# Retuned emission timing for the opening norms, the last head's tail and reload, and the output phase's mixing

A Trainium2 kernel in Tile, reviewed for correctness before it was run.

## The reference

~~~python
import jax, jax.numpy as jnp
from jax import lax
import numpy as np
D_MODEL = 1024
BATCH = 1
SEQ = 1024
DEPTH = 2
DEC_BATCH = 8
DEC_SEQ = 1
PAST_LEN = 8192
PAGE_SIZE = 128
N_MIXERS = 2
EXPAND = 2
D_INNER = EXPAND * D_MODEL
A_EXPAND_RATIO = 128
A_HEADS = D_MODEL // A_EXPAND_RATIO
A_DK = A_EXPAND_RATIO
A_DV = D_INNER // A_HEADS
A_CHUNK = 64
B_CHUNK = 128
B_GROUPS = 8
B_DG = D_INNER // B_GROUPS
PLE_DIM = 256
N_A = (DEPTH + 1) // 2
N_B = DEPTH // 2
EPS = 1e-6
kernel_name = "hgrn2_chunkmlp_hybrid_step"
def rmsnorm(x, g):
    xf = x.astype(jnp.float32)
    y = xf * lax.rsqrt(jnp.mean(xf * xf, axis=-1, keepdims=True) + EPS)
    return (y * g.astype(jnp.float32)).astype(x.dtype)
def layernorm(x, g, b):
    xf = x.astype(jnp.float32)
    mu = jnp.mean(xf, axis=-1, keepdims=True)
    xc = xf - mu
    y = xc * lax.rsqrt(jnp.mean(xc * xc, axis=-1, keepdims=True) + EPS)
    return (y * g.astype(jnp.float32) + b.astype(jnp.float32)).astype(x.dtype)
def hgrn2_chunkwise(q, k, v, logf, s0):
    B, L = q.shape[0], q.shape[1]
    c = min(A_CHUNK, L)
    n = -(-L // c)
    pad = n * c - L
    def prep(a):
        a = jnp.pad(a.astype(jnp.float32), ((0, 0), (0, pad), (0, 0), (0, 0)))
        return a.reshape(B, n, c, a.shape[2], a.shape[3]).swapaxes(0, 1)
    qc, kc, vc, gc = prep(q), prep(k), prep(v), prep(logf)
    causal = jnp.tril(jnp.ones((c, c), dtype=bool))[None, :, :, None, None]
    def step(S, inp):
        qb, kb, vb, gb = inp
        b = jnp.cumsum(gb, axis=1)
        o_inter = jnp.einsum('bthk,bhkv->bthv', qb * jnp.exp(b), S)
        diff = jnp.where(causal, b[:, :, None] - b[:, None, :], -jnp.inf)
        att = jnp.einsum('bthk,bshk,btshk->btsh', qb, kb, jnp.exp(diff))
        o = o_inter + jnp.einsum('btsh,bshv->bthv', att, vb)
        b_last = b[:, -1]
        k_dec = kb * jnp.exp(b_last[:, None] - b)
        S = jnp.exp(b_last)[..., None] * S + jnp.einsum('bshk,bshv->bhkv', k_dec, vb)
        return S, o
    S, o = lax.scan(step, s0.astype(jnp.float32), (qc, kc, vc, gc))
    o = o.swapaxes(0, 1).reshape(B, n * c, q.shape[2], v.shape[3])[:, :L]
    return o, S
def hgrn2_mixer(h, s0, w_in, lb, g_norm, w_out):
    B, L, _ = h.shape
    proj = h @ w_in
    q, f, i, z = jnp.split(proj, [D_MODEL, 2 * D_MODEL, 2 * D_MODEL + D_INNER], axis=-1)
    q = jax.nn.silu(q).reshape(B, L, A_HEADS, A_DK)
    lbh = lb.astype(jnp.float32).reshape(A_HEADS, A_DK)
    fpre = f.astype(jnp.float32).reshape(B, L, A_HEADS, A_DK)
    logf = jnp.logaddexp(jnp.log(lbh), jnp.log1p(-lbh) + jax.nn.log_sigmoid(fpre))
    k = -jnp.expm1(logf)
    v = i.reshape(B, L, A_HEADS, A_DV)
    o, S = hgrn2_chunkwise(q, k, v, logf, s0)
    o = rmsnorm(o, g_norm).reshape(B, L, D_INNER).astype(h.dtype)
    return (o * jax.nn.silu(z)) @ w_out, S
def chunk_mlp_mixer(h, w_in, ln_g, ln_b, w_sp, b_sp, w_out):
    B, L, _ = h.shape
    proj = h @ w_in
    u, v, z = jnp.split(proj, 3, axis=-1)
    u = jax.nn.gelu(u)
    v = layernorm(jax.nn.gelu(v), ln_g, ln_b)
    c = B_CHUNK
    n = -(-L // c)
    pad = n * c - L
    vc = jnp.pad(v, ((0, 0), (0, pad), (0, 0))).reshape(B, n, c, B_GROUPS, B_DG)
    w = jnp.where(jnp.tril(jnp.ones((c, c), dtype=bool))[None], w_sp, 0.0)
    s = jnp.einsum('gts,bnsgd->bntgd', w, vc) + b_sp.T[None, None, :, :, None]
    s = s.reshape(B, n * c, D_INNER)[:, :L]
    y = (u * s * jax.nn.silu(z)) @ w_out
    v_tail = v[:, ((L - 1) // c) * c:]
    return y, v_tail
def trunk(x, p, s_hgrn, lbs, norm_mix, w_in_a, gnorm_a, w_out_a, w_in_b, ln_v_g, ln_v_b,
          w_spatial, b_spatial, w_out_b, norm_ple, w_ple_gate, w_ple_proj, norm_final):
    h = x
    new_s, new_v = [], []
    for i in range(DEPTH):
        j = i // N_MIXERS
        hn = rmsnorm(h, norm_mix[i])
        if i % N_MIXERS == 0:
            y, S = hgrn2_mixer(hn, s_hgrn[j], w_in_a[j], lbs[j], gnorm_a[j], w_out_a[j])
            new_s.append(S)
        else:
            y, vt = chunk_mlp_mixer(hn, w_in_b[j], ln_v_g[j], ln_v_b[j], w_spatial[j], b_spatial[j], w_out_b[j])
            new_v.append(vt)
        h = h + y
        gate = jax.nn.sigmoid(rmsnorm(h, norm_ple[i]) @ w_ple_gate[i])
        h = h + gate * (p[i] @ w_ple_proj[i])
    return rmsnorm(h, norm_final), jnp.stack(new_s), jnp.stack(new_v)
def setup_inputs(seed: int = 0) -> dict:
    key = jax.random.key(seed)
    ks = jax.random.split(key, 24)
    nrm = jax.random.normal
    f32 = jnp.float32
    return {
        "x_prompt": nrm(ks[0], (BATCH, SEQ, D_MODEL), f32),
        "x_sample": nrm(ks[1], (DEC_BATCH, DEC_SEQ, D_MODEL), f32),
        "state_hgrn": nrm(ks[2], (N_A, DEC_BATCH, A_HEADS, A_DK, A_DV), f32),
        "p_prompt": nrm(ks[3], (DEPTH, BATCH, SEQ, PLE_DIM), f32),
        "p_sample": nrm(ks[4], (DEPTH, DEC_BATCH, DEC_SEQ, PLE_DIM), f32),
        "norm_mix": 1.0 + 0.05 * nrm(ks[5], (DEPTH, D_MODEL), f32),
        "w_in_a": nrm(ks[6], (N_A, D_MODEL, 3 * D_INNER), f32) * D_MODEL ** -0.5,
        "lb_logits": nrm(ks[7], (N_A, A_HEADS * A_DK), f32),
        "gnorm_a": 1.0 + 0.05 * nrm(ks[8], (N_A, A_DV), f32),
        "w_out_a": nrm(ks[9], (N_A, D_INNER, D_MODEL), f32) * D_INNER ** -0.5,
        "w_in_b": nrm(ks[10], (N_B, D_MODEL, 3 * D_INNER), f32) * D_MODEL ** -0.5,
        "ln_v_g": 1.0 + 0.05 * nrm(ks[11], (N_B, D_INNER), f32),
        "ln_v_b": 0.02 * nrm(ks[12], (N_B, D_INNER), f32),
        "w_spatial": nrm(ks[13], (N_B, B_GROUPS, B_CHUNK, B_CHUNK), f32) * B_CHUNK ** -0.5,
        "b_spatial": 1.0 + 0.1 * nrm(ks[14], (N_B, B_GROUPS, B_CHUNK), f32),
        "w_out_b": nrm(ks[15], (N_B, D_INNER, D_MODEL), f32) * D_INNER ** -0.5,
        "norm_ple": 1.0 + 0.05 * nrm(ks[16], (DEPTH, D_MODEL), f32),
        "w_ple_gate": nrm(ks[17], (DEPTH, D_MODEL, D_MODEL), f32) * D_MODEL ** -0.5,
        "w_ple_proj": nrm(ks[18], (DEPTH, PLE_DIM, D_MODEL), f32) * PLE_DIM ** -0.5,
        "norm_final": 1.0 + 0.05 * nrm(ks[19], (D_MODEL,), f32),
    }
def reference(x_prompt, x_sample, state_hgrn, p_prompt, p_sample, norm_mix, w_in_a, lb_logits,
              gnorm_a, w_out_a, w_in_b, ln_v_g, ln_v_b, w_spatial, b_spatial, w_out_b,
              norm_ple, w_ple_gate, w_ple_proj, norm_final):
    lb_cum = jnp.cumsum(jax.nn.softmax(lb_logits.astype(jnp.float32), axis=0), axis=0)
    lbs = lb_cum - lb_cum[0:1]
    s_zero = jnp.zeros((N_A, x_prompt.shape[0], A_HEADS, A_DK, A_DV), jnp.float32)
    y_prompt, state_hgrn_prompt, chunk_v_prompt = trunk(
        x_prompt, p_prompt, s_zero, lbs, norm_mix, w_in_a, gnorm_a, w_out_a, w_in_b, ln_v_g, ln_v_b,
        w_spatial, b_spatial, w_out_b, norm_ple, w_ple_gate, w_ple_proj, norm_final)
    y_sample, state_hgrn_sample, chunk_v_sample = trunk(
        x_sample, p_sample, state_hgrn, lbs, norm_mix, w_in_a, gnorm_a, w_out_a, w_in_b, ln_v_g, ln_v_b,
        w_spatial, b_spatial, w_out_b, norm_ple, w_ple_gate, w_ple_proj, norm_final)
    return (y_prompt, y_sample, state_hgrn_prompt, state_hgrn_sample, chunk_v_prompt, chunk_v_sample)
_drawn_inputs = setup_inputs
def setup_inputs(seed=0):
    import zlib
    import numpy as np
    out = dict(_drawn_inputs(seed))
    spreads = {}
    factors = {'ln_v_b': 2.907, 'norm_ple': 5.219}
    for name, (base, spread) in spreads.items():
        noise = np.random.default_rng([zlib.crc32(name.encode()), seed]).standard_normal(out[name].shape)
        drawn = base * np.exp(spread * noise) if base else spread * noise
        out[name] = __import__('jax').numpy.asarray(drawn.astype(out[name].dtype))
    for name, factor in factors.items():
        out[name] = (out[name] * factor).astype(out[name].dtype)
    return out
~~~

## The kernel before

This version passed the check below.

Parts that the change does not touch are left out, as marked.

~~~python
import itertools
from contextlib import ExitStack
import concourse.bass as bass
import concourse.tile as tile
from concourse import mybir
from concourse._compat import with_exitstack
F32 = mybir.dt.float32
F32R = mybir.dt.float32r
I32 = mybir.dt.int32
U8 = mybir.dt.uint8
AF = mybir.ActivationFunctionType
ALU = mybir.AluOpType
PSUM = bass.MemoryType.PSUM
DRAM = bass.MemoryType.DRAM
P = 128
D = 1024
KT = D // P
SEQ = 1024
NS = 8
T = SEQ + NS
DI = 2048
MI = DI // P
NH = 8
DV = 256
PD = 256
EPS = 1e-6
CLAMP = 2.0 ** -26
PRI = 400
NWARM = 12
ZQ = 7
ZR = 3
GP = (0, 2)
FDEL = ((2, 2), (2, 2), (1, 3))
SQD = (0, 10, 14)
KB = 1
SDEL = ((6, 2), (4, 1), (4, 1))
NDEL = (((1, 2), (1, 3), (2, 2)), ((2, 2), (2, 4), (3, 3)))
OFF = (0, 384, 768)
W = (384, 384, 264)
NT = (3, 3, 2)
CH = (0, 1, 2)
class Ticks:
    def __init__(self):
        self.now = 0
        self.procs = []
    def spawn(self, gen, delay=0):
        self.procs.append([self.now + delay, None, gen])
    def tick(self):
        self.now += 1
        for p in list(self.procs):
            self._run(p)
    def _run(self, p):
        while p in self.procs and self.now >= p[0] and (p[1] is None or p[1]()):
            try:
                y = next(p[2])
            except StopIteration:
                self.procs.remove(p)
                return
            if callable(y):
                p[0], p[1] = self.now, y
                if not y():
                    return
            else:
                p[0], p[1] = self.now + y, None
@with_exitstack
def trunk_kernel(ctx, tc, xT, st, pT, nrm, wina, lbl, gna, wouta, winb, lng, lnb, lngr, lnbr,
# ... lines 67 to 69 left out
    V, A, G, PE = nc.vector, nc.scalar, nc.gpsimd, nc.tensor
    ctx.enter_context(tc.manual_schedule(engines={mybir.EngineType.PE}))
    tk = Ticks()
    def pool(stack, name, bufs=1, **kw):
        return stack.enter_context(tc.tile_pool(name=name, bufs=bufs, reuse_waits="tile", **kw))
    cp = pool(ctx, "const")
    dram = ctx.enter_context(tc.tile_pool(name="dram", bufs=1, space=DRAM))
# ... lines 77 to 79 left out
    ident = cp.tile([P, P], F32, name="ident")
    mhalf = cp.tile([P, 8], F32, name="mhalf")
    V.memset(mhalf, -0.5)
    ones = cp.tile([P, P], F32, name="ones")
    g32 = cp.tile([P, 5, KT], F32, name="g32")
    ozd = [dram.tile([P, MI, W[c]], F32, name=f"ozd{c}") for c in CH]
    ppd = [[dram.tile([P, T], F32, name=f"ppd{l}_{m}") for m in range(KT)] for l in range(2)]
    with ExitStack() as s:
        zp = pool(s, "warm")
        zps = pool(s, "warm_ps", space=PSUM)
        zf = zp.tile([P, P], F32, name="zf")
        V.memset(zf, 0.0)
        zr = zp.tile([P, P], F32R, name="zr")
        V.tensor_copy(zr, zf)
        zo = zps.tile([P, 512], F32, name="zo")
# ... lines 95 to 117 left out
    def split_weights(src, width, names, pl):
        hi = pl.tile([P, width], F32R, name=names[0], **names[2])
        lo = pl.tile([P, width], F32R, name=names[1], **names[2])
# ... lines 121 to 123 left out
    PLAIN = ("whi", "wlo", {})
    SUMS = ("shi", "slo", dict(bufs=4))
    staged = {}
    def fetch_weights(n):
# ... lines 128 to 130 left out
        staged[n] = wp.tile([P, 1024], F32, name="wstg")
        nc.sync.dma_start(staged[n], src)
    def load(n, wait=False):
        if n >= len(order) or n in loaded or wait and order[n][0] == "B":
            return
        if order[n][0][0].isupper():
# ... lines 137 to 143 left out
    def load_unit(key, m, f=None):
        a = []
        for _ in range(2):
            third = key != "Z" and nst[0] % 3 == 2
            a.append(ws[0].tile([P, 1024], F32, name="wstg3", bufs=1) if third else
                     wp.tile([P, 1024], F32, name="wstg"))
# ... lines 150 to 155 left out
        t = ws[0].tile([P, 512], F32, name="ssum", bufs=2)
# ... lines 157 to 161 left out
        t3 = ws[0].tile([P, 512], F32, name="ssum", bufs=2)
# ... lines 163 to 180 left out
    def split(hi, lo, src, eng=V):
        last["split"] = A.copy(hi, src)
        last["lo"] = eng.tensor_tensor(lo, src, hi.bitcast(F32), ALU.subtract)
    def mm3(ps, wh, wl, xh, xl, first, last, more=False):
        PE.matmul(ps, wh, xh, start=first, stop=False, skip_group_check=more)
        PE.matmul(ps, wh, xl, start=False, stop=False, skip_group_check=more)
# ... lines 187 to 189 left out
    def rsqrt(sp, e, n):
        y = sp.tile([P, n], F32, name=f"rsq{n}", bufs=2)
# ... lines 192 to 202 left out
    def accum_sq(sp, ssq, src, first, last, w, eng=G, own=False):
# ... lines 204 to 206 left out
        sq = sp.tile([P, 384], F32, name="sql", bufs=1) if last or own else sp.tile([P, 384], F32, name="tmp", bufs=4)
# ... lines 208 to 217 left out
    def norm_sum(sp, ssq, c):
        cols = NT[c] + (c == 2)
        pss = pp.tile([P, 512], F32, name="pss", tag="po", bufs=1)
# ... lines 221 to 229 left out
        e = sp.tile([P, 3], F32, name="rms_e", bufs=2)
        V.tensor_scalar(e, pss[:, :3], D * EPS, None, ALU.add)
        return rsqrt(sp, e, 3)
    def norm_bc(y, c):
        pbc = p2[0].tile([P, 512], F32, name="pbc", tag="p2", bufs=2)
# ... lines 235 to 238 left out
    def norm_proc(sp, ssq, src, gi, hh, hl, c, d, own=False):
# ... lines 240 to 246 left out
        for j in range(KT):
            t = src(j) if own else sp.tile([P, 384], F32, name="tmp", bufs=4)
# ... lines 249 to 256 left out
    def proj(wt, xh, xl, c):
        wh, wl = wt
        ps = pp.tile([P, 512], F32, name="ps_proj", tag="mm", bufs=3)
# ... lines 260 to 264 left out
    def load_p(ap, l, c, ph, pl, behind=None, to=None, single=False):
        stg = ap.tile([P, 2, W[c]], F32, name=f"pstg{c}", bufs=1)
        if single:
            ph[c], pl[c] = [ap.tile([P, 2, W[c]], F32R, name=f"p{x}{c}") for x in "hl"]
            for k in range(2):
                load_split(ph[c][:, k], pl[c][:, k], pT[l][:, k, OFF[c]:OFF[c] + W[c]], stg[:, k])
            return
        nc.sync.dma_start(stg, pT[l][:, :, OFF[c]:OFF[c] + W[c]])
        ph[c], pl[c] = to or [ap.tile([P, 2, W[c]], F32R, name=f"p{x}{c}") for x in "hl"]
        with tc.issue_after(behind.ins) if behind is not None else ExitStack():
            A.copy(ph[c], stg)
        V.tensor_tensor(pl[c], stg, ph[c].bitcast(F32), ALU.subtract)
    def places(stg):
        n = [0]
        def place(c, mm):
            pl_, tag, bufs = stg[n[0] % len(stg)]
            n[0] += 1
            return pl_.tile([P, 384], F32, name="pple_t", tag=tag, bufs=bufs)[:, :W[c]]
        return place
    def pple(l, ph, pl, half, place):
        wh, wl = take("p", l, half)
        for c in CH:
            for mm in range(4):
                ps = pp.tile([P, 512], F32, name="ps_pple", tag="mm", bufs=3)
                for k in range(2):
                    b = 2 * mm + k
                    mm3(ps[:, :W[c]], blk(wh, b), blk(wl, b), ph[c][:, k, :], pl[c][:, k, :], k == 0, k == 1)
                t = place(c, mm)
                with tc.high_priority(offset=0 if half and not l else PRI):
                    last["pple"] = A.copy(t, ps[:, :W[c]])
                nc.sync.dma_start(ppd[l][4 * half + mm][:, OFF[c]:OFF[c] + W[c]], t)
                yield 1
    def load_split(hi, lo, src, stg):
        nc.sync.dma_start(stg, src)
        split(hi, lo, stg)
    def load_zt(zt, parts, stage, n=2, lag=0, tie=True):
        todo = [(ozd[c][:, k0 + k:k0 + k + n, :], *(x[:, k:k + n, :] for x in zt[c, k0][:2]), W[c])
                for c, k0 in parts for k in range(0, zt[c, k0][2], n)]
        return load_list(todo, stage, lag, tie)
    def load_list(todo, stage, lag=0, tie=True, behind=False):
        stg = []
        def fetch(i):
            if i < len(todo):
                stg.append(stage(todo[i][3]))
                last["zt"] = nc.sync.dma_start(stg[i], todo[i][0])
        for i in range(len(todo) + lag):
            if not lag:
                fetch(i)
            if i >= lag:
                _, zh, zl, _ = todo[i - lag]
                with tc.issue_after(rest["u2"].ins) if behind else ExitStack():
                    hi = A.copy(zh, stg[i - lag])
                if tie:
                    tc.keep_in_program_order(hi)
                with tc.issue_after(rest["sum"].ins) if behind else ExitStack():
                    V.tensor_tensor(zl, stg[i - lag], zh.bitcast(F32), ALU.subtract)
            if lag:
                fetch(i)
            yield
    def stage2(tp, bufs):
        return lambda w: tp.tile([P, 2, 384], F32, name="zstg", bufs=bufs)[:, :, :w]
    def one(tile):
        return lambda w: tile()[:, :w].rearrange("p (k t) -> p k t", k=1)
    def run(gen):
        for _ in gen:
            pass
    def out_half(ps, wt, zt, c, hf):
        for k in range(8):
            k0 = max(q for cc, q in zt if cc == c and q <= 8 * hf + k)
            zh, zl = (x[:, 8 * hf + k - k0, :] for x in zt[c, k0][:2])
            mm3(ps[:, :W[c]], blk(wt[0], k), blk(wt[1], k), zh, zl,
                k == 0, k == 7)
            if k % 4 == 3:
                yield 2
    def new_zt():
        return {(c, 0): (hh[c], hl[c], 8) for c in CH}
    def p_in_act(l, stage, load=True):
        fh, fl = (t.rearrange("p k t -> p (k t)")[:, :2 * T].rearrange("p (k t) -> p k t", k=2)
                  for t in (hh[2], hl[2]))
        for c in CH:
            o = slice(OFF[c], OFF[c] + W[c])
            for k in range(2 if load else 0):
                load_split(fh[:, k, o], fl[:, k, o], pT[l][:, k, o], stage(W[c]))
        return ([fh[:, :, OFF[c]:OFF[c] + W[c]] for c in CH], [fl[:, :, OFF[c]:OFF[c] + W[c]] for c in CH])
    def mix_rows(b11, b12, b21, b22):
# ... lines 350 to 356 left out
    TS = ("t1", "t2", "t3", "t4")
    tdr = [{n: dram.tile([P, 4, 384], F32, name=f"d{i}{n}") for n in TS} for i in range(4)]
    def store_sums(d, j, rows):
        for n, x in zip(("t1", "t3", "t4", "t2"), rows):
            nc.sync.dma_start(d[n][:, j, :], x)
    def mix_early(todo, tiles, wait=0, between=8):
        for i, (d, j, k) in enumerate(todo):
            t = tiles()
# ... lines 365 to 368 left out
            store_sums(d, j, t)
            if wait or i == 3:
                yield wait
    def unit(wt, b, up, out, pre=None, early=False, then={}):
# ... lines 373 to 377 left out
        def bank():
            return pp.tile([P, 512], F32, name="ps_proj", tag="mm", bufs=3)
        def prod(ps, w, x, more=False):
            for k in range(4):
                mm3(ps[:, :384], blk(w[0], k), blk(w[1], k), x[0][:, k, :], x[1][:, k, :], k == 0 and not more,
                    k == 3, more)
            tk.tick()
        def last(m):
            pre(m, 2)
            out(m, 2, proj((w0, w1)[m], xh, xl, 2)[:, :W[2]])
# ... lines 388 to 399 left out
        u2 = up.tile([P, 384], F32, name="u2", bufs=2)
# ... lines 401 to 415 left out
        u4 = up.tile([P, 384], F32, name="u4", bufs=2)
# ... lines 417 to 420 left out
        psd_ = pp.tile([P, 384], F32, name="ps_d", tag="pA", bufs=1)
        prod(psd_, s3, t3)
        c22 = up.tile([P, 384], F32, name="c22", bufs=2)
# ... lines 424 to 434 left out
        pre(1, 0)
        prod(psd_, a22, t4, True)
        with tc.high_priority(offset=PRI):
            rest["sum"] = V.tensor_tensor(u2, psd_, u2, ALU.add)
        out(1, 0, u2)
        after(7)
        if not early:
            last(1)
    def halves(c, *names):
        return {n: tuple(x[:, 4 * j:4 * j + 4, :] for x in (hh[c], hl[c])) for j, n in enumerate(names)}
    ap = pool(ctx, "act")
    def new_act():
        return ([ap.tile([P, KT, W[c]], F32R, name=f"bh{c}") for c in CH],
                [ap.tile([P, KT, W[c]], F32R, name=f"bl{c}") for c in CH])
    sA = ExitStack()
    hh, hl = new_act()
    fq = pool(sA, "fkq")
    s0 = ExitStack()
    sp = pool(s0, "n0")
    p2[0] = pool(s0, "p2a", space=PSUM)
    sX = ExitStack()
    xp = pool(sX, "xrows", side="right")
    xs = [(sp if c == 2 else xp).tile([P, KT, W[c]], F32, name=f"xs{c}") for c in CH]
    def load_x(c):
        for j in range(0, KT, 2):
            nc.sync.dma_start(xs[c][:, j:j + 2, :], xT[:, j:j + 2, OFF[c]:OFF[c] + W[c]])
    loaded[0] = [t.rearrange("p k t -> p (k t)")[:, :1024] for t in (hh[2], hl[2])]
    w0stg = wp.tile([P, 1024], F32, name="wstg")
    def first_weights(a, b):
        load_split(loaded[0][0][:, a:b], loaded[0][1][:, a:b], wproj[0, 0][:, a:b], w0stg[:, a:b])
    ph, pl = [None] * 3, [None] * 3
    first_weights(0, 2 * P)
    load_p(sp, 0, 0, ph, pl, single=True)
    first_weights(2 * P, 1024)
    load_x(0)
    nc.sync.dma_start(ones, cst[1])
    nc.sync.dma_start(ident, cst[0])
    nc.sync.dma_start(g32, nrm)
    lb = fq.tile([P, 4, NH], F32, name="lb")
    nc.sync.dma_start(lb[:, 0, :], lbl)
    load_p(sp, 0, 1, ph, pl)
    fetch_weights(1)
    load_p(sp, 0, 2, ph, pl)
    fetch_weights(2)
    load_x(1)
    load_x(2)
    V.tensor_scalar(g32, g32, 32.0, None, ALU.mult)
    fill = pple(0, ph, pl, 0, places([(sp, "pple_t", 9)] * 9 + [(fq, "f", 3)] * 3))
    def first_norm(c):
        if c:
            yield SQD[c]
        sq = sp.tile([P, KT, 384], F32, name="sq0", bufs=2)[:, :, :W[c]]
        for j in range(0, KT, 2):
            with tc.issue_after(last["pple" if c == 1 else "split4"].ins) if c else ExitStack():
                A.activation(sq[:, j:j + 2, :], xs[c][:, j:j + 2, :], AF.Square)
            if not c:
                V.tensor_tensor(sq[:, j, :], sq[:, j, :], sq[:, j + 1, :], ALU.add)
        yield from norm_proc(sp, [sq[:, j, :] for j in range(0, KT, 1 if c else 2)], lambda j: xs[c][:, j, :], 0,
                             hh[c], hl[c], c, SDEL[c], True)
    V.tensor_tensor(lb[:, 1, :], lb[:, 0, :], lb[:, 0, :], ALU.subtract)
    A.activation(lb[:, 1, :], lb[:, 1, :], AF.Exp)
    V.reciprocal(lb[:, 2, :], lb[:, 1, :])
    V.tensor_tensor(lb[:, 1, :], lb[:, 1, :], lb[:, 2, :], ALU.mult)
    V.tensor_tensor(lb[:, 2, :], lb[:, 1, :], lb[:, 1, :], ALU.subtract)
    V.tensor_scalar(lb[:, 3, :], lb[:, 2, :], -1.0, 1.0, ALU.mult, ALU.add)
    def proj2(w1, w2, c):
        both = [(wt, pp.tile([P, 512], F32, name="ps_proj", tag="mm", bufs=3)) for wt in (w1, w2)]
        for k in range(KT):
            for (wh, wl), ps in both:
                mm3(ps[:, :W[c]], blk(wh, k), blk(wl, k), hh[c][:, k, :], hl[c][:, k, :], k == 0, k == KT - 1)
            if k in (1, 3, 5):
                tk.tick()
        return [ps for _, ps in both]
    def fk(h, r, wt, c, ps=None):
        w = W[c]
        ps = ps or proj(wt, hh[c], hl[c], c)
        f = fq.tile([P, 384], F32, name="f", bufs=3)
        qk = fq.tile([P, 2, 384], F32, name="qk", bufs=4)
        k = qk[:, 1, :]
        with tc.high_priority(offset=PRI):
            A.activation(f[:, :w], ps[:, :w], AF.Sigmoid)
            last["read"] = A.activation(k[:, :w], ps[:, :w], AF.Sigmoid, scale=-1.0)
        A.activation(f[:, :w], f[:, :w], AF.Identity, scale=lb[:, 3, h:h + 1], bias=lb[:, 2, h:h + 1])
        A.activation(k[:, :w], k[:, :w], AF.Copy, scale=lb[:, 3, h:h + 1])
        r["f"].append(f)
        r["qk"].append(qk)
        tk.tick()
    def qq(h, r, wt, c, ps=None):
        w = W[c]
        ps = ps or proj(wt, hh[c], hl[c], c)
        sg = fq.tile([P, 384], F32, name="sg", bufs=2)
        with tc.high_priority(offset=PRI):
            last["read"] = A.activation(sg[:, :w], ps[:, :w], AF.Sigmoid)
            V.tensor_tensor(r["qk"][c][:, 0, :w], ps[:, :w], sg[:, :w], ALU.mult)
        tk.tick()
    def new_head():
        return dict(f=[], qk=[], vh=[], vl=[], zs={}, dec={}, oz={})
    for c in CH:
        tk.spawn(first_norm(c))
    tk.tick()
    for i, _ in enumerate(fill):
        if i == 5:
            load(2)
# ... lines 538 to 548 left out
    zd = [[dram.tile([P, 2, W[c]], F32, name=f"zd{h}_{c}") for c in CH] for h in range(NH - 1)]
    gn16 = fq.tile([P, 2], F32, name="gn16")
    nc.sync.dma_start(gn16, gna)
    V.tensor_scalar(gn16, gn16, 16.0, None, ALU.mult)
    def z_gate(out, src, m, w, sg=None):
        sg = sg or fq.tile([P, 384], F32, name="sg", bufs=2)
# ... lines 555 to 560 left out
    with ExitStack() as sZ:
        zx = pool(sZ, "zforms")
        ws[0] = pool(sZ, "wsumz")
        xz = [tuple(zx.tile([P, 4, 384], F32R, name=f"xz{x}{i}") for x in "hl") for i in range(4)]
# ... lines 565 to 586 left out
    mask = wa.tile([P, 2, 384], U8, name="mask")
    for i in range(2):
        mf = fq.tile([P, 384], F32, name="sg", bufs=2)
        nc.sync.dma_start(mf, msk[:, i, :])
        V.tensor_copy(mask[:, i, :], mf)
    pC = pa.tile([P, 384], F32, name="pC")
    V.memset(pC, 0.0)
    pD = pp.tile([P, 512], F32, name="pD", tag="pA", bufs=1)
    V.memset(pD, 0.0)
    qm = wa.tile([P, NS, 32], F32, name="qm")
    G.memset(qm, 0.0)
    def head_proj(h, r):
# ... lines 599 to 610 left out
        r["vs"] = wa.tile([NS, DV], F32, name="vs", bufs=1)
        tk.spawn(sample(h, r), 1)
        tk.spawn(recur(h, r), 1)
        for m in range(2):
            wt = take("a", 16 + 2 * h + m)
            for c in CH:
                w = W[c]
                ps = proj(wt, hh[c], hl[c], c)
                vf = wa.tile([P, 384], F32, name="vf", bufs=2)
                with tc.high_priority(offset=PRI):
                    last["read"] = A.copy(vf[:, :w], ps[:, :w])
                tk.spawn(v_token_major(h, r, m, c, vf), 3)
                tk.tick()
        if h < NH - 1:
            return
        def zz(wt, m, c):
            if not m:
                r["zs"][c] = wa.tile([P, 2, W[c]], F32, name=f"zs{c}")
            ps = proj(wt, hh[c], hl[c], c)
            z_gate(r["zs"][c][:, m, :], ps[:, :W[c]], m, W[c])
            tk.tick()
            if m == 1:
                r[f"z{c}"] = True
        wz, wz1 = take("a", 32 + 2 * h), take("a", 33 + 2 * h)
        zt.update(new_zt())
        for c in (2, 0, 1):
            zz(wz, 0, c)
            zz(wz1, 1, c)
            if c == 2:
                for cc in (0, 1):
                    tk.spawn(reload(r, cc))
                r["p"] = p_in_act(0, lambda w: wa.tile([P, 384], F32, name="vf", bufs=2)[:, :w])
    def reload(r, c):
        yield lambda: not any(p[2].__name__ == "mix_more" for p in tk.procs)
        lag = 2 + c
        gen = load_zt(zt, [(c, 0)], (stage2(wa, 2), one(lambda: fq.tile([P, 384], F32, name="f", bufs=3)))[c],
                      2 - c, lag, False)
        for _ in range(lag):
            next(gen)
        yield lambda: r.get(f"z{c}")
        for _ in gen:
            yield 1
    def v_token_major(h, r, m, c, vf):
        if not m:
            r["vh"].append(wa.tile([P, NT[c], DV], F32R, name=f"vh{c}"))
            r["vl"].append(wa.tile([P, NT[c], DV], F32R, name=f"vl{c}"))
        pt = pp.tile([P, 3, P], F32, name="pt_v", tag="mm", bufs=3)
# ... lines 658 to 664 left out
        if m:
            r[f"v{c}"] = True
        return
        yield
    DEC = (1, 9, 17)
# ... lines 670 to 673 left out
    def visit(w, X, Y, q8, k8, kept, q, k):
        todo, busy = [[] for _ in range(4)], [0] * 4
        def job(row, out, kt, qt, n):
            todo[row // 32].append((row, out, kt, qt, n))
        for o in range(0, w, P):
            for i in range(2):
# ... lines 680 to 694 left out
    def decay(h, r, c):
# ... lines 696 to 700 left out
        M = wa.tile([P, 2, 384], F32, name="M", bufs=2)
        Y, X = M[:, 0, :], M[:, 1, :]
# ... lines 703 to 717 left out
        for lv in (1, 2, 4, 8, 16, 32, 64):
# ... lines 719 to 722 left out
            if lv == 8:
                yield 2
                k8 = wa.tile([P, 384], F32, name="k8", bufs=KB)
                q8 = wa.tile([P, 192], F32, name="q8", bufs=KB)
# ... lines 727 to 729 left out
            elif lv in (16, 32):
                kept[lv] = wa.tile([P, 2, 192], F32, name=f"qk{lv}", bufs=KB)
                with tc.high_priority(offset=PRI):
                    A.copy(at(kept[lv], 0, (192, 2), (lv, n), (1, lv)), lev)
            elif lv == 64:
                yield 7 if h else 6
# ... lines 736 to 738 left out
            t2 = tcur.rearrange("p (n two) -> p two n", two=2)
            with tc.high_priority(offset=PRI if h == NH - 1 else 0):
                V.tensor_tensor(lev, lev, t2.rearrange("p two (n o) -> p two n o", o=1).broadcast_to([P, 2, n, lv]),
                                ALU.mult)
            tn = wa.tile([P, n], F32, name=f"t{2 * lv}", bufs=4 if lv == 64 else 1 if lv < 4 else 2)
            V.tensor_tensor(tn, t2[:, 0], t2[:, 1], ALU.mult)
            tcur = tn[:, :]
        ah = wa.tile([P, 384], F32R, name="ah", bufs=2)
        al = wa.tile([P, 384], F32R, name="al", bufs=2)
        split(ah[:, :w], al[:, :w], pC[:, :w])
        qh = wa.tile([P, 384], F32R, name="qh", bufs=2)
        ql_ = wa.tile([P, 384], F32R, name="ql", bufs=2)
        split(qh[:, :w], ql_[:, :w], q[:, :w], G)
        yield 4
        pt = pp.tile([P, 3, P], F32, name="pt_k", tag="mm", bufs=3)
        for i in range(NT[c]):
            PE.transpose(pt[:, i, :], blk(k, i), ident)
        kh = wa.tile([P, 384], F32R, name="kh", bufs=2)
        kl_ = wa.tile([P, 384], F32R, name="kl", bufs=2)
# ... lines 758 to 761 left out
        r["dec"][c] = (ah, al, qh, ql_, kh, kl_, tcur)
    last_head = [False]
    def out_sum(po, ss):
        on = wa.tile([P, DV], F32, name="on", bufs=6)
        with tc.high_priority(offset=PRI):
            A.copy(on, po)
            A.activation(po, po, AF.Square, accum_out=ss)
        return on
    def out_scale(ss, n):
        e = wa.tile([P, n], F32, name=f"ss_e{n}", bufs=2)
        with tc.high_priority(offset=PRI):
            V.tensor_scalar(e, ss, DV * EPS, None, ALU.add)
        return rsqrt(wa, e, n)
    def out_transpose(on, tag="mm"):
        pt = pp.tile([P, 2, P], F32, name="pt_o", tag=tag, bufs=3 if tag == "mm" else 1)
# ... lines 777 to 779 left out
    def recur(h, r):
        S = Sh = Sl = None
        for c in CH:
            yield lambda: c in r["dec"] and r.get(f"v{c}") and slot(r, 1)
            ah, al, qh, ql, kh, kl, t128 = r["dec"][c]
            ss = wa.tile([P, 3], F32, name="ss", bufs=2)
            ons = []
            for i in range(NT[c]):
                n = OFF[c] // P + i
                vh, vl = r["vh"][c][:, i, :], r["vl"][c][:, i, :]
                pd = pa.tile([P, DV], F32, name="pd", bufs=1)
                po = pp.tile([P, DV], F32, name="po", tag="po", bufs=1)
                mm3(pd, blk(kh, i), blk(kl, i), vh, vl, True, True)
                mm3(po, blk(ah, i), blk(al, i), vh, vl, True, n == 0)
                if n:
                    mm3(po, blk(qh, i), blk(ql, i), Sh, Sl, False, True)
                Sn = wa.tile([P, DV], F32, name="S", bufs=2)
                with tc.high_priority(offset=PRI):
# ... lines 798 to 801 left out
                    S = Sn
                    if n < 7:
                        Sh = wa.tile([P, DV], F32R, name="Sh", bufs=2)
                        Sl = wa.tile([P, DV], F32R, name="Sl", bufs=2)
                        split(Sh, Sl, S)
                if n == 7:
                    nc.sync.dma_start(so_p[h], S)
                ons.append(out_sum(po, ss[:, i:i + 1]))
                yield 4 if i < NT[c] - 1 else 1
            tk.spawn(finish(h, r, c, ss, ons), 1)
    def finish(h, r, c, ss, ons):
        n = NT[c]
        if h < NH - 1:
            r["zs"][c] = wa.tile([P, 2, W[c]], F32, name=f"zs{c}")
            nc.sync.dma_start(r["zs"][c], zd[h][c])
            r[f"z{c}"] = True
        y = out_scale(ss[:, :n], n)
        yield 2
        with tc.issue_after(last["read"].ins):
            for i in range(n):
                A.activation(ons[i], ons[i], AF.Copy, scale=y[:, i:i + 1])
        yield (3, 3, 7)[c]
        yield lambda: r.get(f"z{c}") and slot(r, 2)
        oz = r["oz"][c] = wa.tile([P, 2, 384], F32, name="oz", bufs=2)
        for i in range(n):
            pt = out_transpose(ons[i], "pt")
            with tc.high_priority(offset=PRI):
                V.tensor_tensor(oz[:, :, i * P:(i + 1) * P], pt, r["zs"][c][:, :, i * P:(i + 1) * P], ALU.mult)
            yield 4 if i < n - 1 else 1
        if c < 2:
# ... lines 832 to 836 left out
    def sample(h, r):
        q, f, k = r["qk"][2][:, 0, :], r["f"][2], r["qk"][2][:, 1, :]
        qs = wa.tile([P, 3, NS], F32, name="qs", bufs=1)
# ... lines 840 to 844 left out
        for j in range(2):
            S0 = wa.tile([P, 4, DV], F32, name="S0", bufs=2)
# ... lines 847 to 849 left out
        vd = dram.tile([NS, DV], F32, name=f"vd{h}")
        nc.sync.dma_start(vd, r["vs"])
        for j in range(2):
            S0 = Ss[j]
            vb = wa.tile([P, 4, DV], F32, name="vb", bufs=1)
            nc.sync.dma_start(vb, vd.rearrange("(c two) v -> two c v", two=2)[j].partition_broadcast(P))
            yield 4
            for c in range(4):
                b = 2 * c + j
                with tc.issue_after(last["read"].ins):
                    A.activation(S0[:, c, :], S0[:, c, :], AF.Copy, scale=qs[:, 0, b:b + 1])
                V.scalar_tensor_tensor(S0[:, c, :], vb[:, c, :], qs[:, 1, b:b + 1], S0[:, c, :],
# ... lines 862 to 865 left out
        pos = pp.tile([P, DV], F32, name="pos", tag="mm", bufs=3)
# ... lines 867 to 870 left out
        ss = wa.tile([P, 1], F32, name="ss1", bufs=1)
# ... lines 872 to 888 left out
    def head_tiles():
        t = [wa.tile([P, 2, 384], F32, name="zstg", bufs=2) for _ in range(2)]
# ... lines 891 to 908 left out
    def last_fill():
        def halves_of_m():
            while True:
                yield wa.tile([P, 384], F32, name="pple_t", tag="vf", bufs=2)
                t = wa.tile([P, 2, 384], F32, name="pple_t", tag="M", bufs=2)
# ... lines 914 to 924 left out
        for c in (0, 1):
            pre[c] = pp.tile([P, 512], F32, name="ps_o", tag="mm", bufs=3)
# ... lines 927 to 933 left out
    xm = [(tx.tile([P, 4, 384], F32R, name=f"xmh{i}"), tx.tile([P, 4, 384], F32R, name=f"xml{i}")) for i in range(3)]
    hd = [dram.tile([P, T], F32, name=f"hd{m}") for m in range(KT)]
    p2[0] = pool(ctx, "p2b", space=PSUM)
    def open_rows():
        s = ExitStack()
        hp = pool(s, "h", side="right")
        rows = [[hp.tile([P, W[c]], F32, name=f"h{c}_{m}") for m in range(KT)] for c in CH]
        return s, rows, pool(s, "small", side="right")
    sH, hr, sp = open_rows()
    def new_ssq():
        return [sp.tile([P, W[c]], F32, name=f"ssq{c}", bufs=1) for c in CH]
    def out_phase(key, b, ssq, first, done, pre, begin):
        with ExitStack() as s:
            ws[0] = pool(s, "wsumo")
            up = pool(s, "uo")
            def raw():
                return sp.tile([P, 384], F32, name="raw", tag="tmp", bufs=4)
            def zr(w):
                return up.tile([P, 384], F32, name="zr", bufs=ZR)[:, :w]
# ... lines 953 to 971 left out
            def bank():
                return pp.tile([P, 512], F32, name="ps_o", tag="mm", bufs=3)
            def part(ps, wt, c, first, last):
                for k in range(8):
                    xh, xl = ([x[:, k] for x in b["c2"]] if c == 2 else
# ... lines 977 to 1001 left out
            for c in CH:
                add(1, c, plain(pp.tile([P, 384], F32, name="ps_o1", tag=("pA", "po", "pt")[c], bufs=1), wt, c), False)
# ... lines 1004 to 1022 left out
            def quarter(n):
# ... lines 1024 to 1026 left out
                return [(src[:, k, :], b[n][0][:, k, :], b[n][1][:, k, :], 384) for k in range(4)]
            def steps(gen, n):
                return lambda: [next(gen, None) for _ in range(n)]
            def units(f, ms, then):
                for m in ms:
# ... lines 1032 to 1036 left out
                    unit(wt, bb, up, lambda i, c, src: add(m + i, c, src, f == 1),
                         early=int(f == 0 and m in (2, KT - 2)),
                         then=hooks)
            gen = [None]
            def mix1():
                next(mixer, None)
            def jobs(n):
                return lambda: [next(gen[0], None) for _ in range(n)]
            def rows_of(m):
                def go():
                    for i in (2, 3):
                        load_h(m + i)
                return go
            def exchange():
                assert next(mixer, None) is None
                o = dict(b)
                for n, to in (("b11", "b11"), ("b21", "t2"), ("b12", "b21"), ("b22", "t1"),
                              ("t2", "t3"), ("t1", "b22"), ("t3", "t4"), ("t4", "b21")):
                    b[n] = o[to]
                todo = quarter("b11") + quarter("b21") + quarter("b12") + quarter("b22")
                todo += [(ozd[2][:, 8 + k, :], b["c2"][0][:, k, :], b["c2"][1][:, k, :], W[2]) for k in range(8)]
                todo += quarter("t2") + quarter("t1") + quarter("t3") + quarter("t4")
                turns = itertools.cycle([zr] * ZR + [lambda w: raw()[:, :w]] * 4)
                gen[0] = load_list(todo, lambda w: next(turns)(w), ZR + 4, False, True)
                steps(gen[0], ZR + 4)()
            def last_exchange():
                b["b12"] = b["t1"]
                gen[0] = load_list(quarter("b12"), zr, ZR, False)
                steps(gen[0], ZR)()
            units(0, range(2, KT, 2), {2: (rows_of(2), {5: mix1}),
                                       4: (rows_of(4), {2: mix1}),
                                       KT - 2: (exchange, {2: jobs(4), 3: jobs(4), 5: jobs(6), 7: jobs(6)})})
            for m in range(2):
                wt = take(key, m, 1)
                for c in CH:
                    ps = plain(bank(), wt, c)
                    if (m, c) < (1, 1):
                        jobs(4)()
                    add(m, c, ps, True)
            def rest_and_squares():
                jobs(5)()
                with tc.issue_after(rest["u2"].ins):
                    for sq in later:
                        sq()
            units(1, range(2, KT - 2, 2), {2: (None, {2: rest_and_squares}), KT - 4: (last_exchange, {4: jobs(4)})})
            wts = [take(key, m, 1) for m in (KT - 2, KT - 1)]
            for c in CH:
                for m, wt in zip((KT - 2, KT - 1), wts):
                    add(m, c, plain(bank(), wt, c), True)
    def ple(l, ep, hh, hl, ssq, done, mid=None):
        def group(m, c, wg, pj):
            w = W[c]
            pg = proj(wg, hh[c], hl[c], c)
            gt = sp.tile([P, 384], F32, name="tmp", bufs=4)
            with tc.high_priority(offset=PRI if m >= KT - 2 else 0):
                A.activation(gt[:, :w], pg[:, :w], AF.Sigmoid)
                V.tensor_tensor(gt[:, :w], gt[:, :w], pj[:, OFF[c]:OFF[c] + w], ALU.mult)
                V.tensor_tensor(hr[c][m], hr[c][m], gt[:, :w], ALU.add)
            accum_sq(sp, ssq[c], hr[c][m], m == 0, m == KT - 1, w)
            if l and m < 2 and c in GP:
                A.activation(hr[c][m], hr[c][m], AF.Copy, scale=g32[:, 4, m:m + 1])
            if l == 0:
                nc.sync.dma_start(hd[m][:, OFF[c]:OFF[c] + w], hr[c][m])
            tk.tick()
        def start(m):
            pj = ep.tile([P, T], F32, name="pj", bufs=2)
# ... lines 1103 to 1184 left out
    vraw = [dram.tile([P, 8, DV], F32, name=f"vraw{g}") for g in range(8)]
    lg = wb.tile([P, 2, MI], F32, name="lg")
    nc.sync.dma_start(lg[:, 0, :], lng)
    nc.sync.dma_start(lg[:, 1, :], lnb)
    stats = wb.tile([P, 8, MI, 6], F32, name="stats")
    gvs = wb.tile([P, MI, NS], F32, name="gvs")
    def wide():
        return wb.tile([P, 384], F32, name="u", bufs=6)
# ... lines 1193 to 1199 left out
    def vstore(m, c, gv):
        pt = pp.tile([P, 3, P], F32, name="pt_g", tag="pt", bufs=1)
# ... lines 1202 to 1229 left out
    wst = wb2.tile([P, 8, P], F32, name="wst")
    nc.sync.dma_start(wst, wsp)
    G.affine_select(wst, wst, [[0, 8], [1, P]], ALU.is_ge, 0.0, base=0, channel_multiplier=-1)
    bspb = wb2.tile([P, 8, P], F32, name="bspb")
    nc.sync.dma_start(bspb, bsp.partition_broadcast(P))
    w0 = wb2.tile([P, 8, 1], F32, name="w0")
    nc.sync.dma_start(w0, wsp[0, :, 0:1].partition_broadcast(P))
    rw = wb2.tile([P, 8, P], F32, name="rw")
    def row_sums():
        for g in range(8):
            pr = pp.tile([P, 512], F32, name="pr", tag="po", bufs=1)
# ... lines 1241 to 1248 left out
    mv = wb.tile([P, 8, 2], F32, name="mv")
    ss_ = wb2.tile([P, MI, NS], F32, name="ss_")
    ln = {}
    def layer_norm():
        for n in range(8):
            V.bn_aggr(mv[:, n, :], stats[:, n].rearrange("p m s -> p (m s)"))
        ve = wb.tile([P, 8], F32, name="ve")
        V.tensor_scalar(ve, mv[:, :, 1], EPS, None, ALU.add)
        ln["rstd"] = rsqrt(wb, ve, 8)
        sv = wb2.tile([P, MI, NS], F32, name="sv")
        sx = wb2.tile([P, MI, NS], F32, name="sx")
        s1 = wb.tile([P, NS], F32, name="s1")
        se = wb.tile([P, 8], F32, name="se")
        def reduce(src):
            V.tensor_reduce(s1, src.rearrange("p m b -> p b m"), mybir.AxisListType.X, ALU.add)
        def total():
            pr = pp.tile([P, 512], F32, name="pr", tag="po", bufs=1)
# ... lines 1266 to 1277 left out
        sr_e = wb.tile([P, 8], F32, name="sr_e")
# ... lines 1279 to 1290 left out
    def spatial(g, vn, us, wt, then={}, early=False):
        bts = []
        for mm in range(2):
            bt = wb2.tile([P, P], F32, name="bt", bufs=2)
# ... lines 1295 to 1298 left out
        def pre(mm, c):
            m = 2 * g + mm
            w, nt, n0 = W[c], NT[c], OFF[c] // P
            pss = p2[0].tile([P, 3, P], F32, name="psp", tag="p2", bufs=2)
            for i in range(nt):
                PE.matmul(pss[:, i, :], vn[:, n0 + i, mm * P:(mm + 1) * P], wst[:, g, :], start=True, stop=True)
            s = ss[mm, c] = wb2.tile([P, 384], F32, name="s", bufs=3)
# ... lines 1306 to 1313 left out
        def out(mm, c, src):
            w, s = W[c], ss[mm, c]
            sg = wb2.tile([P, 384], F32, name="sg", bufs=2)
# ... lines 1317 to 1327 left out
    def sums_b():
        t = stats.rearrange("p n m s -> p (n m s)")
        t = [t[:, :384], t[:, 384:]] + [wb2.tile([P, 384], F32, name=f"mix{i}") for i in range(2)]
        yield from mix_early([(tdr[3], j, 0) for j in range(4)] + [(tdr[2], j, 8) for j in range(2)], lambda: t)
        yield
    for g in range(8):
# ... lines 1334 to 1338 left out
        vn = wb2.tile([P, 8, DV], F32, name="vn", bufs=1)
# ... lines 1340 to 1342 left out
        gb = wb2.tile([P, 2, DV], F32, name="gb", bufs=1)
# ... lines 1344 to 1351 left out
        else:
            zt = {(0, 0): (hh[0], hl[0], 8), (1, 0): (*xm[1], 4), (1, 4): (*xm[0], 4), (2, 0): (hh[2], hl[2], 8)}
            ph, pl = p_in_act(1, None, False)
            free = ws[0].tile([P, 1024], F32, name="wstg3", bufs=1)
# ... lines 1356 to 1363 left out
            def first():
                fetch(ZQ)()
                p_in_act(1, lambda w: ws[0].tile([P, 512], F32, name="ssum", bufs=2)[:, :w])
# ... lines 1367 to 1370 left out
    def begin(up, raw, rows, load_h):
        place = itertools.cycle([(up, n, 2, 384) for n in ("u2", "u2", "u4", "u4", "c22", "c22")] + [(ws[0], "ssum", 2, 512)] * 2)
        def to(c, mm):
# ... lines 1374 to 1376 left out
            return pl_.tile([P, n], F32, name="pple_t", tag=tag, bufs=bufs)[:, :W[c]]
        turns = itertools.cycle([lambda: up.tile([P, 384], F32, name="zr", bufs=ZR)] * ZR + [raw] * 4 +
                                [lambda: sp.tile([P, 384], F32, name="sql", bufs=1)])
# ... lines 1380 to 1390 left out
    with ExitStack() as sE:
        ep = pool(sE, "end")
        ssq4 = new_ssq()
        def final(c):
# ... lines 1395 to 1400 left out
            if c in GP:
                pbs = sp.tile([P, 384], F32, name="tmp", bufs=4)
                with tc.high_priority(offset=PRI):
                    A.copy(pbs[:, :w], pbc[:, :w])
            for j in range(0, KT, 2):
                t = ep.tile([P, 2, 384], F32, name="yt", bufs=6)
# ... lines 1407 to 1416 left out
def kernel(**inputs):
# ... lines 1418 to 1428 left out
    def wtiles(w):
        K, M = w.shape
# ... lines 1431 to 1438 left out
    msk = np.stack([np.tile(m0, (1, 3)), np.tile(m1, (1, 3))], axis=1).astype(np.float32)
# ... lines 1440 to 1471 left out
    for n, a in arrays.items():
        feed["in_" + n] = a
        args.append(nc.dram_tensor("in_" + n, a.shape, _mybir.dt.from_np(a.dtype), kind="ExternalInput").ap())
    for n, s in outs.items():
        args.append(nc.dram_tensor("out_" + n, s, _mybir.dt.float32, kind="ExternalOutput").ap())
# ... lines 1477 to 1487 left out
~~~

## The change

The change shortens stalls at three places in the schedule: the start-up norms, the last HGRN2 head, and the output projections. It moves the later prompt-feature loads forward, halves the partial squares that two of the norms feed to TensorE, adds finer ticks inside `proj2` with new delays, and issues a Sigmoid early. On the last head it raises the gate's priority, shortens the wait in `finish`, and spaces the second reload's ScalarE copies behind the output evacuations. The arithmetic is otherwise meant to stay the same.

~~~diff
--- before.py
+++ after.py
@@ -30,11 +30,11 @@
 ZQ = 7
 ZR = 3
 GP = (0, 2)
 FDEL = ((2, 2), (2, 2), (1, 3))
-SQD = (0, 10, 14)
+SQD = (0, 12, 17)
 KB = 1
-SDEL = ((6, 2), (4, 1), (4, 1))
+SDEL = ((8, 2), (7, 2), (8, 2))
 NDEL = (((1, 2), (1, 3), (2, 2)), ((2, 2), (2, 4), (3, 3)))
 OFF = (0, 384, 768)
 W = (384, 384, 264)
 NT = (3, 3, 2)
@@ -290,19 +290,19 @@
                     b = 2 * mm + k
                     mm3(ps[:, :W[c]], blk(wh, b), blk(wl, b), ph[c][:, k, :], pl[c][:, k, :], k == 0, k == 1)
                 t = place(c, mm)
                 with tc.high_priority(offset=0 if half and not l else PRI):
-                    last["pple"] = A.copy(t, ps[:, :W[c]])
+                    last["out"] = last["pple"] = A.copy(t, ps[:, :W[c]])
                 nc.sync.dma_start(ppd[l][4 * half + mm][:, OFF[c]:OFF[c] + W[c]], t)
                 yield 1
     def load_split(hi, lo, src, stg):
         nc.sync.dma_start(stg, src)
         split(hi, lo, stg)
-    def load_zt(zt, parts, stage, n=2, lag=0, tie=True):
+    def load_zt(zt, parts, stage, n=2, lag=0, tie=True, behind=None):
         todo = [(ozd[c][:, k0 + k:k0 + k + n, :], *(x[:, k:k + n, :] for x in zt[c, k0][:2]), W[c])
                 for c, k0 in parts for k in range(0, zt[c, k0][2], n)]
-        return load_list(todo, stage, lag, tie)
-    def load_list(todo, stage, lag=0, tie=True, behind=False):
+        return load_list(todo, stage, lag, tie, behind)
+    def load_list(todo, stage, lag=0, tie=True, behind=None):
         stg = []
         def fetch(i):
             if i < len(todo):
                 stg.append(stage(todo[i][3]))
@@ -311,13 +311,14 @@
             if not lag:
                 fetch(i)
             if i >= lag:
                 _, zh, zl, _ = todo[i - lag]
-                with tc.issue_after(rest["u2"].ins) if behind else ExitStack():
+                first = behind and behind()
+                with tc.issue_after(first.ins) if first else ExitStack():
                     hi = A.copy(zh, stg[i - lag])
                 if tie:
                     tc.keep_in_program_order(hi)
-                with tc.issue_after(rest["sum"].ins) if behind else ExitStack():
+                with tc.issue_after(rest["sum"].ins) if first and "sum" in rest else ExitStack():
                     V.tensor_tensor(zl, stg[i - lag], zh.bitcast(F32), ALU.subtract)
             if lag:
                 fetch(i)
             yield
@@ -465,17 +466,17 @@
     ph, pl = [None] * 3, [None] * 3
     first_weights(0, 2 * P)
     load_p(sp, 0, 0, ph, pl, single=True)
     first_weights(2 * P, 1024)
+    load_p(sp, 0, 1, ph, pl)
     load_x(0)
     nc.sync.dma_start(ones, cst[1])
     nc.sync.dma_start(ident, cst[0])
     nc.sync.dma_start(g32, nrm)
     lb = fq.tile([P, 4, NH], F32, name="lb")
     nc.sync.dma_start(lb[:, 0, :], lbl)
-    load_p(sp, 0, 1, ph, pl)
+    load_p(sp, 0, 2, ph, pl)
     fetch_weights(1)
-    load_p(sp, 0, 2, ph, pl)
     fetch_weights(2)
     load_x(1)
     load_x(2)
     V.tensor_scalar(g32, g32, 32.0, None, ALU.mult)
@@ -488,22 +489,27 @@
             with tc.issue_after(last["pple" if c == 1 else "split4"].ins) if c else ExitStack():
                 A.activation(sq[:, j:j + 2, :], xs[c][:, j:j + 2, :], AF.Square)
             if not c:
                 V.tensor_tensor(sq[:, j, :], sq[:, j, :], sq[:, j + 1, :], ALU.add)
-        yield from norm_proc(sp, [sq[:, j, :] for j in range(0, KT, 1 if c else 2)], lambda j: xs[c][:, j, :], 0,
-                             hh[c], hl[c], c, SDEL[c], True)
+        if c:
+            with tc.high_priority(offset=PRI):
+                V.tensor_tensor(sq[:, 0:4, :], sq[:, 0:4, :], sq[:, 4:8, :], ALU.add)
+        parts = [sq[:, j, :] for j in (range(4) if c else range(0, KT, 2))]
+        yield from norm_proc(sp, parts, lambda j: xs[c][:, j, :], 0, hh[c], hl[c], c, SDEL[c], True)
+    gone = sp.tile([P, NH], F32, name="gone")
     V.tensor_tensor(lb[:, 1, :], lb[:, 0, :], lb[:, 0, :], ALU.subtract)
     A.activation(lb[:, 1, :], lb[:, 1, :], AF.Exp)
     V.reciprocal(lb[:, 2, :], lb[:, 1, :])
     V.tensor_tensor(lb[:, 1, :], lb[:, 1, :], lb[:, 2, :], ALU.mult)
     V.tensor_tensor(lb[:, 2, :], lb[:, 1, :], lb[:, 1, :], ALU.subtract)
     V.tensor_scalar(lb[:, 3, :], lb[:, 2, :], -1.0, 1.0, ALU.mult, ALU.add)
+    A.activation(gone, lb[:, 3, :], AF.Sigmoid)
     def proj2(w1, w2, c):
         both = [(wt, pp.tile([P, 512], F32, name="ps_proj", tag="mm", bufs=3)) for wt in (w1, w2)]
         for k in range(KT):
             for (wh, wl), ps in both:
                 mm3(ps[:, :W[c]], blk(wh, k), blk(wl, k), hh[c][:, k, :], hl[c][:, k, :], k == 0, k == KT - 1)
-            if k in (1, 3, 5):
+            if k < KT - 2:
                 tk.tick()
         return [ps for _, ps in both]
     def fk(h, r, wt, c, ps=None):
         w = W[c]
@@ -626,9 +632,10 @@
         def zz(wt, m, c):
             if not m:
                 r["zs"][c] = wa.tile([P, 2, W[c]], F32, name=f"zs{c}")
             ps = proj(wt, hh[c], hl[c], c)
-            z_gate(r["zs"][c][:, m, :], ps[:, :W[c]], m, W[c])
+            with tc.high_priority(offset=PRI):
+                z_gate(r["zs"][c][:, m, :], ps[:, :W[c]], m, W[c])
             tk.tick()
             if m == 1:
                 r[f"z{c}"] = True
         wz, wz1 = take("a", 32 + 2 * h), take("a", 33 + 2 * h)
@@ -643,14 +650,14 @@
     def reload(r, c):
         yield lambda: not any(p[2].__name__ == "mix_more" for p in tk.procs)
         lag = 2 + c
         gen = load_zt(zt, [(c, 0)], (stage2(wa, 2), one(lambda: fq.tile([P, 384], F32, name="f", bufs=3)))[c],
-                      2 - c, lag, False)
+                      2 - c, lag, False, lambda: last["out"] if c else None)
         for _ in range(lag):
             next(gen)
         yield lambda: r.get(f"z{c}")
-        for _ in gen:
-            yield 1
+        for i, _ in enumerate(gen):
+            yield 1 if i < 2 or i % 2 or not c else 2
     def v_token_major(h, r, m, c, vf):
         if not m:
             r["vh"].append(wa.tile([P, NT[c], DV], F32R, name=f"vh{c}"))
             r["vl"].append(wa.tile([P, NT[c], DV], F32R, name=f"vl{c}"))
@@ -764,9 +771,9 @@
     def out_sum(po, ss):
         on = wa.tile([P, DV], F32, name="on", bufs=6)
         with tc.high_priority(offset=PRI):
             A.copy(on, po)
-            A.activation(po, po, AF.Square, accum_out=ss)
+            last["out"] = A.activation(po, po, AF.Square, accum_out=ss)
         return on
     def out_scale(ss, n):
         e = wa.tile([P, n], F32, name=f"ss_e{n}", bufs=2)
         with tc.high_priority(offset=PRI):
@@ -819,9 +826,9 @@
         yield 2
         with tc.issue_after(last["read"].ins):
             for i in range(n):
                 A.activation(ons[i], ons[i], AF.Copy, scale=y[:, i:i + 1])
-        yield (3, 3, 7)[c]
+        yield (3, 3, 7)[c] if h < NH - 1 else 2
         yield lambda: r.get(f"z{c}") and slot(r, 2)
         oz = r["oz"][c] = wa.tile([P, 2, 384], F32, name="oz", bufs=2)
         for i in range(n):
             pt = out_transpose(ons[i], "pt")
@@ -1056,16 +1063,16 @@
                 todo = quarter("b11") + quarter("b21") + quarter("b12") + quarter("b22")
                 todo += [(ozd[2][:, 8 + k, :], b["c2"][0][:, k, :], b["c2"][1][:, k, :], W[2]) for k in range(8)]
                 todo += quarter("t2") + quarter("t1") + quarter("t3") + quarter("t4")
                 turns = itertools.cycle([zr] * ZR + [lambda w: raw()[:, :w]] * 4)
-                gen[0] = load_list(todo, lambda w: next(turns)(w), ZR + 4, False, True)
+                gen[0] = load_list(todo, lambda w: next(turns)(w), ZR + 4, False, lambda: rest["u2"])
                 steps(gen[0], ZR + 4)()
             def last_exchange():
                 b["b12"] = b["t1"]
                 gen[0] = load_list(quarter("b12"), zr, ZR, False)
                 steps(gen[0], ZR)()
             units(0, range(2, KT, 2), {2: (rows_of(2), {5: mix1}),
-                                       4: (rows_of(4), {2: mix1}),
+                                       4: (rows_of(4), {5: mix1}),
                                        KT - 2: (exchange, {2: jobs(4), 3: jobs(4), 5: jobs(6), 7: jobs(6)})})
             for m in range(2):
                 wt = take(key, m, 1)
                 for c in CH:
~~~

## The check

The check is the build for the chip, then a run in the instruction-level simulator with its race detector on. The run must end, and the outputs must be finite and agree with the reference within bounds. The ways it can end:

A. it passes
B. a data race: two accesses to the same memory (SBUF, PSUM or DRAM) that nothing orders, a PSUM bank conflict among them
C. a semaphore race: a wait that different increments can meet, or an increment or clear that is not ordered with a wait and can change what the wait sees
D. deadlock or hang: instructions wait on each other for ever, whether the build finds the cycle, the simulator stops, or the run times out
E. NaN or inf turns up in an output or on the way
F. wrong values: finite, but they differ from the reference by more than the check allows
G. a read of memory that was never written or still holds another tile's data, or an access out of bounds
H. the build refuses the kernel: no space, an operand or instruction that the hardware rules do not allow, or a check of the builder such as low-precision accumulation
I. the chip stops the program with an error

## The review, before the run

Tile derives semaphores from traced order, and PE is scheduled manually. The risks are therefore a read traced before its write, a slot cycle, or a Python error. An ordinary unsynchronised access is unlikely.

**Start-up ticks (least trusted).**
- A norm must emit its writes to `hh[c]` before `proj2(..., c)` traces its reads. No condition enforces this; only tick counts do.
- If `norm_proc` yields just `d[0]` and `d[1]`, chunk 0 reaches `norm_bc` at tick 1+8+2 = 11, inside the 12-step fill.
- Chunk 1 reaches it at 1+12+7+2 = 22, and chunk 2 at 1+17+8+2 = 28.
- `if k < KT - 2` gives six ticks per `proj2`, and `fk` and `qq` add two, so a chunk takes eight.
- If the fill ends at tick 13, chunk 1's projection starts after tick 21 and chunk 2's after 29. Chunk 1 would then be late by one tick. One further tick in the omitted fill or head-0 loop makes every chunk valid.
- A late norm would make a matmul read never-written `hh[1]`. The delays were retuned together with the finer ticks, so an off-by-one is possible but not established.
- `last["split4"]` is needed at tick 18 and can come from chunk 0's norm at tick 11.

**Partial squares.** For chunks 1 and 2, `sq[:, 0:4, :] += sq[:, 4:8, :]` follows all four Square calls. `parts` then lists four slices that cover all eight. Chunk 0 already passed four parts, so `norm_sum` handles that length. `sq0` has two slots; chunk 2 waits for chunk 0's sum, which is traced earlier. Safe.

**`gone`.** It is written once after `lb[:, 3, :]` is complete and never read. It needs 32 data bytes per partition in `sp`. Only a completely full SBUF would refuse it. By the Trainium skill's page on activation LUTs, it can bring the table switch forward, and it changes no value used later.

**Load order.** `load_p` for chunks 1 and 2 moves ahead of other transfers. Each has its own `pstg{c}`, and the `wstg` order is unchanged. Safe.

**`load_list`.** `behind` is now a callable or None, and the visible caller that passed True is converted. `last["out"]` exists from the first fill. Both it and `hi` are ScalarE instructions, and `rest["sum"]` and the subtract are both VectorE. Each edge points to an earlier traced instruction, so the edges alone form no cycle.

**Reload pacing.** Chunk 1 has eight one-row items. The last is emitted ten ticks after the first, where it used to be seven. The reader is the early output product in `last_fill`. If the twelve-step `pple` half precedes that product, the reload is still complete. If not, and nothing in the left-out lines stops the trace, stale `hh[1]` would give finite wrong values. `ozd` rows 0 to 7 belong to heads 0 to 3 and are long finished.

**Last `finish`.**
- `oz` has two slots and the `pt` tag has one. If chunk 2 allocated `oz` while chunk 0 still had a transpose to emit, `pt` and `oz` could wait on each other.
- With recurrence starting at R and the gates ready, chunk 0 transposes at R+17, 21 and 25 and stores at R+26. Chunk 1 starts at R+29 and chunk 2 at R+37.
- That leaves two live `oz` tiles. A late z flag could squeeze the gap; the hidden `slot(r, 2)` also limits entry.

**Gate priority.** `zz` changes only scheduling preference. `sg` and `zs{c}` keep their first-write order.

**Mixing hook.** `mix1` moves from point 2 to point 5 of unit 4, a point unit 2 already uses. The number of `next(mixer)` calls before the assertion in `exchange` is unchanged, and the stores are still traced before the reads. PSUM tags and bank counts are unchanged.

**Numerics.** Only the association of the sum of squares changes, in fp32.

The chunk-1 norm is the closest call, followed by the `oz` overlap. The coordinated retuning makes a working schedule more likely than not.

Chances: A 0.64, B 0.01, C 0.01, D 0.11, E 0.03, F 0.06, G 0.08, H 0.05, I 0.01.

Forecast: A

## The result

The version read memory that it had not written, or went out of bounds.

~~~text
RuntimeError: Attempt to read data for sbuf tensor bh1_137 (id: 13) accessed memory that's uninitialized
~~~

## The repair

A later version passed the same check. Against the failing version:

~~~diff
--- before.py
+++ after.py
@@ -25,19 +25,19 @@
 PD = 256
 EPS = 1e-6
 CLAMP = 2.0 ** -26
 PRI = 400
 NWARM = 12
 ZQ = 7
 ZR = 3
 GP = (0, 2)
 FDEL = ((2, 2), (2, 2), (1, 3))
-SQD = (0, 12, 17)
+SQD = (0, 11, 17)
 KB = 1
 SDEL = ((8, 2), (7, 2), (8, 2))
 NDEL = (((1, 2), (1, 3), (2, 2)), ((2, 2), (2, 4), (3, 3)))
 OFF = (0, 384, 768)
 W = (384, 384, 264)
 NT = (3, 3, 2)
 CH = (0, 1, 2)
 class Ticks:
     def __init__(self):
@@ -480,27 +480,23 @@
     load_x(1)
     load_x(2)
     V.tensor_scalar(g32, g32, 32.0, None, ALU.mult)
     fill = pple(0, ph, pl, 0, places([(sp, "pple_t", 9)] * 9 + [(fq, "f", 3)] * 3))
     def first_norm(c):
         if c:
             yield SQD[c]
         sq = sp.tile([P, KT, 384], F32, name="sq0", bufs=2)[:, :, :W[c]]
         for j in range(0, KT, 2):
-            with tc.issue_after(last["pple" if c == 1 else "split4"].ins) if c else ExitStack():
+            with tc.issue_after(last["pple" if c == 1 else "split"].ins) if c else ExitStack():
                 A.activation(sq[:, j:j + 2, :], xs[c][:, j:j + 2, :], AF.Square)
             if not c:
                 V.tensor_tensor(sq[:, j, :], sq[:, j, :], sq[:, j + 1, :], ALU.add)
-        if c:
-            with tc.high_priority(offset=PRI):
-                V.tensor_tensor(sq[:, 0:4, :], sq[:, 0:4, :], sq[:, 4:8, :], ALU.add)
-        parts = [sq[:, j, :] for j in (range(4) if c else range(0, KT, 2))]
-        yield from norm_proc(sp, parts, lambda j: xs[c][:, j, :], 0, hh[c], hl[c], c, SDEL[c], True)
+        yield from norm_proc(sp, [sq[:, j, :] for j in range(0, KT, 1 if c else 2)], lambda j: xs[c][:, j, :], 0, hh[c], hl[c], c, SDEL[c], True)
     gone = sp.tile([P, NH], F32, name="gone")
     V.tensor_tensor(lb[:, 1, :], lb[:, 0, :], lb[:, 0, :], ALU.subtract)
     A.activation(lb[:, 1, :], lb[:, 1, :], AF.Exp)
     V.reciprocal(lb[:, 2, :], lb[:, 1, :])
     V.tensor_tensor(lb[:, 1, :], lb[:, 1, :], lb[:, 2, :], ALU.mult)
     V.tensor_tensor(lb[:, 2, :], lb[:, 1, :], lb[:, 1, :], ALU.subtract)
     V.tensor_scalar(lb[:, 3, :], lb[:, 2, :], -1.0, 1.0, ALU.mult, ALU.add)
     A.activation(gone, lb[:, 3, :], AF.Sigmoid)
     def proj2(w1, w2, c):
~~~

## Which parts matter

Each of these was run through the same check:

- only the part of the repair at lines 34 to 34 (from `SQD = (0, 12, 17)`) of the failing version: passed the check
- only the part of the repair at lines 489 to 489 (from `with tc.issue_after(last["pple" if c == 1 else "split4"].ins) if c els`) of the failing version: read memory that it had not written, or went out of bounds, as before
- only the part of the repair at lines 493 to 497 (from `if c:`) of the failing version: read memory that it had not written, or went out of bounds, as before

## Why

**The fault.** Chunk 1's norm is due one tick too late. The lines are `SQD = (0, 12, 17)` and `SDEL = ((8, 2), (7, 2), (8, 2))`, set against the denser ticks of `if k < KT - 2:` in `proj2`.

The norms are generators that emit instructions only when `tk.tick()` is called. No condition makes `proj2(w1, w2, 1)` wait for the norm that fills `hh[1]` and `hl[1]`. Only tick counts put the writes first.

**The count.** The norms are spawned at tick 0, and the `tk.tick()` before the fill makes it tick 1.
- Chunk 1 first yields `SQD[1]` = 12, so it is due again at tick 13.
- If `norm_proc` adds only its two delays, 7 and 2, it reaches the writes of `hh[1]` at tick 22.
- If each of the fill's 12 trips costs one tick, the fill ends at tick 13.
- Chunk 0's `proj2` ticks after k = 0 to 5, and `fk` and `qq` tick once each. That makes eight ticks, 14 to 21.
- Chunk 1's k = 0 products are therefore traced after tick 21. Tick 22, which would emit the norm's writes, comes only after them.

The first matmul of `mm3` is `PE.matmul(ps, wh, xh, ...)`, and here `xh` is a slice of `hh[1]`, the tile named `bh{c}` with c = 1. A read traced before its write gets no dependency on that write. TensorE is also under `manual_schedule`, so nothing moves the matmul later. It reads bytes never written, which is the message about `bh1_137`.

**Why the earlier version passed.** It had three ticks in `proj2`, so five per chunk. By the same count the norm arrived at tick 1+10+4+1 = 16, and the read came after tick 18. The change moved the read three ticks later but the norm six ticks later, turning a margin of two into minus one. Chunk 2 arrives at 28 against a read after 29, and chunk 0 at 11 against 13, so both are on time.

**The repair.** `SQD = (0, 11, 17)` alone passed. It brings chunk 1's norm to tick 21, just before its first reader is traced. This puts the instructions in the right program order, so the dependency is real and the check is not merely silenced. The order still rests on a tick count, and by this count chunk 1 has no tick to spare.

The change from `"split4"` to `"split"` alone failed as before. Removing the folded sum `sq[:, 0:4, :] += sq[:, 4:8, :]` alone also failed as before. Neither is needed, since the first part passes with both left as they were. Those two parts together, without the first, were not run.

**Not settled.** The ticks in the fill and in head 0's loop, and any further yields inside `norm_proc`, lie in left-out lines. The pair of results, 12 failing and 11 passing, fits the count above exactly. The count itself was not run or printed. A predicate at the start of chunk 1's projection that asserts the norm has been emitted would be sturdier; not run.

## On a chip

Yes: nothing makes the k = 0 matmuls of chunk 1 wait for a norm traced after them, so they would multiply whatever bytes SBUF held and give wrong projections for that chunk of head 0. This rests on the code; no run on a chip is shown, and what SBUF would hold there is not known.

## The review in hindsight

The review named the cause and the number, then forecast A. It wrote: "If the fill ends at tick 13, chunk 1's projection starts after tick 21", "Chunk 1 would then be late by one tick", and that a late norm would make a matmul read "never-written `hh[1]`". That matches the failure, yet G got only 0.08.

The step that went wrong is "The delays were retuned together with the finer ticks, so an off-by-one is possible but not established." It took the joint edit as evidence that the numbers agreed.

Visible lines allowed a sharper test. In `proj2` the tick count went from three to six, which moves chunk 1's read by three. `SQD[1]` rose by 2 and `SDEL[1]` by 3 and 1, which moves its norm by six if `norm_proc` yields each delay once before the writes. On that model the change is safe for chunk 1 only if the old version had at least three ticks to spare there. The review's own model, applied to the old constants, gives 16 against 18, which is two.

The exact fill ticks are left out, so certainty was not available. Still, the only count in hand said late, and the forecast leaned the other way. Its findings on `last["split4"]` and the folded sum hold: the run with both kept passed.

## What to carry to other kernels

Where generators emit instructions by tick count, compute for each consumer the tick of the last needed write and the tick of the first read, before and after the edit. When an edit moves both, compare how far each moved: here the read moved by three and the write by six, and one tick decided the check. A dependency tracker that works from program order cannot protect a read traced before its write, so prefer a condition or an assertion to a tuned delay.
